# A change to a kernel

A Trainium2 kernel in raw Bass. Each change is traced through the code before it is run; then its result is given, and at the end why.

## The inputs

From the reference program:

~~~python
D_MODEL = 2048
BATCH = 1
SEQ = 256
DEPTH = 1
CONF_WIDTH = D_MODEL // 2
CONF_KERNEL = 31
SCONV_WIDTH = D_MODEL // 2
SCONV_KERNEL = 3
HEAD_DIM = 64
N_Q_HEADS = (D_MODEL // 2) // HEAD_DIM
N_KV_HEADS = 4
Q_WIDTH = N_Q_HEADS * HEAD_DIM
KV_WIDTH = N_KV_HEADS * HEAD_DIM
WINDOW = 128
BLOCK = 128
N_BRANCH = 3
D_FF = 4 * D_MODEL
RMS_EPS = 1e-6
LN_EPS = 1e-5
IN_SPLITS = (CONF_WIDTH, CONF_WIDTH,
             SCONV_WIDTH, SCONV_WIDTH, SCONV_WIDTH,
             Q_WIDTH, KV_WIDTH, KV_WIDTH,
             N_BRANCH * D_MODEL)
IN_WIDTH = sum(IN_SPLITS)
kernel_name = "hybrid_conformer_shortconv_swa_sink_block"
_drawn_inputs = setup_inputs
def setup_inputs(seed: int = 0) -> dict:
    key = jax.random.key(seed)
    ks = jax.random.split(key, 20)
    f32 = jnp.float32
    def nrm(k, shape, scale):
        return jax.random.normal(k, shape, f32) * scale
    return {
        "x": nrm(ks[0], (BATCH, SEQ, D_MODEL), 1.0),
        "norm_mix_g": 1.0 + nrm(ks[1], (DEPTH, D_MODEL), 0.02),
        "w_in": nrm(ks[2], (DEPTH, D_MODEL, IN_WIDTH), D_MODEL ** -0.5),
        "gate_b": nrm(ks[3], (DEPTH, N_BRANCH, D_MODEL), 0.02),
        "conf_dw": nrm(ks[4], (DEPTH, CONF_KERNEL, CONF_WIDTH), CONF_KERNEL ** -0.5),
        "conf_ln_g": 1.0 + nrm(ks[5], (DEPTH, CONF_WIDTH), 0.02),
        "conf_ln_b": nrm(ks[6], (DEPTH, CONF_WIDTH), 0.02),
        "w_conf_out": nrm(ks[7], (DEPTH, CONF_WIDTH, D_MODEL), CONF_WIDTH ** -0.5),
        "sconv_w": nrm(ks[8], (DEPTH, SCONV_KERNEL, SCONV_WIDTH), SCONV_KERNEL ** -0.5),
        "w_sconv_out": nrm(ks[9], (DEPTH, SCONV_WIDTH, D_MODEL), SCONV_WIDTH ** -0.5),
        "sinks": nrm(ks[10], (DEPTH, N_Q_HEADS), 0.5),
        "w_attn_out": nrm(ks[11], (DEPTH, Q_WIDTH, D_MODEL), Q_WIDTH ** -0.5),
        "w_mix_out": nrm(ks[12], (DEPTH, D_MODEL, D_MODEL), D_MODEL ** -0.5),
        "norm_ffn_g": 1.0 + nrm(ks[13], (DEPTH, D_MODEL), 0.02),
        "w_up": nrm(ks[14], (DEPTH, D_MODEL, D_FF), D_MODEL ** -0.5),
        "w_down": nrm(ks[15], (DEPTH, D_FF, D_MODEL), D_FF ** -0.5),
        "final_g": 1.0 + nrm(ks[16], (D_MODEL,), 0.02),
    }
def setup_inputs(seed=0):
    import zlib
    import numpy as np
    out = dict(_drawn_inputs(seed))
    spreads = {}
    factors = {'norm_mix_g': 2.852,
     'gate_b': 8.0,
     'conf_ln_g': 60.392,
     'conf_ln_b': 64.0,
     'sinks': 64.0,
     'norm_ffn_g': 11.644,
     'final_g': 8.469}
    for name, (base, spread) in spreads.items():
        noise = np.random.default_rng([zlib.crc32(name.encode()), seed]).standard_normal(out[name].shape)
        drawn = base * np.exp(spread * noise) if base else spread * noise
        out[name] = __import__('jax').numpy.asarray(drawn.astype(out[name].dtype))
    for name, factor in factors.items():
        out[name] = (out[name] * factor).astype(out[name].dtype)
    return out
~~~

## The kernel

This version passes the check below. Parts that the changes do not touch are left out, as marked.

~~~python
import concourse.bass as bass
from concourse import mybir
from contextlib import ExitStack
F32 = mybir.dt.float32
F32R = mybir.dt.float32r
ACT = mybir.ActivationFunctionType
ALU = mybir.AluOpType
AX = mybir.AxisListType
P = 128
D = 2048
SEQ = 256
FF = 4 * D
NT = D // P
W2 = D // 2
HT = W2 // P
TAPS = 31
TAPS3 = 3
HD = 64
HEADS = W2 // HD
KVH = 4
KVW = KVH * HD
BLK = 128
SC = 3 * BLK
MASKED = -3.0e38
RMS_EPS = 1e-6
LN_EPS = 1e-5
COLS = 256
KT = 4
ROWS = KT * P
RING = 4
LOOKAHEAD = 3
KFULL = D // ROWS
KHALF = W2 // ROWS
DCOLS = 512
DKT = KT * COLS // DCOLS
DROWS = DKT * P
KDOWN = D // DROWS
NBLK = D // DCOLS
# ... lines 39 to 42 left out
PR_GB, PR_G2, PR_G1 = 0, 48, 80
PR_LNG, PR_LNB, PR_W3, PR_DW = 128, 136, 144, 256
PR_A, PR_B = 64, 40
class Phase:
    def __init__(self, name, trips, groups, slab0, group0):
        self.name, self.trips, self.slab0, self.group0 = name, trips, slab0, group0
        self.slabs = []
        for n, size in enumerate(groups):
            self.slabs += [(n, i, size) for i in range(size)]
        self.ngroups = len(groups)
        self.nslabs = len(self.slabs)
        assert self.nslabs % RING == 0
def plan():
# ... lines 56 to 62 stand in the diff
        s, g = s + trips * ph.nslabs, g + trips * ph.ngroups
    for name, trips, groups in (("up", 4, [KFULL] * 2), ("down", NBLK // 2, [KDOWN] * 2)):
        ph = phases[name] = Phase(name, trips, groups, s, g)
        s, g = s + trips * ph.nslabs, g + trips * ph.ngroups
    return phases
PH = plan()
CHUNKS = FF // D
CHUNK_SLABS = sum(PH[name].trips * PH[name].nslabs for name in ("up", "down"))
CHUNK_GROUPS = sum(PH[name].trips * PH[name].ngroups for name in ("up", "down"))
TOTAL = PH["up"].slab0 + CHUNKS * CHUNK_SLABS
CONV_SHORT = dict(enumerate([2, 2, 2, 1, 2, 2, 2, 0, 1, 1, 1, 0]))
CONV_B = dict(enumerate([1, 1, 2, 1, 0, 2, 2, 1, 1, 1, 2, 1]))
AT = {"scores": (2, 4), "top": (2, 4), "exp": ((3, 3), (6, 6)), "norm": (4, 7), "transpose": (6, 9),
# ... lines 76 to 81 stand in the diff
            body(PH[name], c, t)
    body(PH["glu"], 0, 0)
    loop("glu", first=1)
    loop("short")
    body(PH["kv"], 0, 0)
    for t in range(PH["q"].trips):
        body(PH["q"], 0, t)
    body("v tokens", 0, 0)
    loop("B")
# ... lines 91 to 97 stand in the diff
    loop("down", first=1)
    with eng.Fori(1, CHUNKS - 1) as c:
        loop("up", c)
        loop("down", c)
    loop("up", CHUNKS - 1)
    for t in range(PH["down"].trips):
        body(PH["down"], CHUNKS - 1, t)
# ... lines 105 to 110 left out
def build(nc, x, norm_mix_g, w_in, gate_b, conf_dw, conf_ln_g, conf_ln_b, w_conf_out, sconv_w,
          w_sconv_out, sinks, w_attn_out, w_mix_out, norm_ffn_g, w_up, w_down, final_g, out):
    w_in, w_conf_out, w_sconv_out = w_in[0], w_conf_out[0], w_sconv_out[0]
    w_attn_out, w_mix_out, w_up, w_down = w_attn_out[0], w_mix_out[0], w_up[0], w_down[0]
    ctx = ExitStack()
    with ctx:
        def sb(name, shape, dt=F32):
            return ctx.enter_context(nc.sbuf_tensor(name, shape, dt))
        def sem(name):
            return ctx.enter_context(nc.semaphore(name))
# ... lines 121 to 127 stand in the diff
        PADL = TAPS - 1
        GLU_AT = HT * 2 * SEQ
        CONV_AT = GLU_AT + HT * (PADL + SEQ)
        REGION = CONV_AT + HT * SEQ
        region = sb("region", [P, REGION])
        def view(name, whole, offset, shape, dt=F32):
            return nc.alloc_sbuf_tensor_at(name, shape, dt, offset=nc.lookup_mloc(whole).addr + 4 * offset)
        z_c = view("z_c", region, 0, [P, HT, 2, SEQ], F32R)
# ... lines 136 to 148 stand in the diff
        k_dup = sb("k_dup", [P, KVH, SEQ])
        v_tok = sb("v_tok", [P, 2, KVW])
        pair = [sb(f"pair{i}", [P, 2, SEQ]) for i in range(3)]
        second = sb("second", [P, 2, SEQ])
        gate = sb("gate", [P, 2, SEQ])
        gated = sb("gated", [P, 2, (TAPS3 - 1) + SEQ])
        probs = sb("probs", [P, 2, 2, SC])
        probs_t = sb("probs_t", [P, 2, SC])
        q_now = sb("q_now", [P, 2, SEQ])
# ... lines 158 to 160 left out
        ident = sb("ident", [P, P])
        ones = sb("ones", [P, P])
        rstd = sb("rstd", [P, SEQ])
        stat = sb("stat", [P, SEQ])
        par = sb("par", [P, 512])
        sinkb = sb("sinkb", [P, HEADS])
        top = sb("top", [P, 2, 2, 2])
        neg_top = sb("neg_top", [P, 2, 2, 2])
        sink_d = sb("sink_d", [P, 2, 2, 2])
        sink_e = sb("sink_e", [P, 2, 2, 2])
# ... lines 171 to 177 stand in the diff
        hi_done, lo_done, slab_used = sem("hi_done"), sem("lo_done"), sem("slab_used")
        half_copied, half_sum, evac_done = sem("half_copied"), sem("half_sum"), sem("evac_done")
        zeroed, consts, par_t, par_ok = sem("zeroed"), sem("consts"), sem("par_t"), sem("par_ok")
        warm, rows_g_in, rows_in = sem("warm"), sem("rows_g_in"), sem("rows_in")
        x_in = [sem(f"x_in{i}") for i in range(4)]
        x_t, x_copied, x_hi, x_hi2, h_lo, x_sq = (sem(n) for n in ("x_t", "x_copied", "x_hi", "x_hi2", "h_lo", "x_sq"))
        fold1, stat1, var1, root1, rstd1 = sem("fold1"), sem("stat1"), sem("var1"), sem("root1"), sem("rstd1")
        glu_sig, glu_done, gated_done, short_step, z_b_f, z_b_hi, z_b_lo = (sem(n) for n in (
            "glu_sig", "glu_done", "gated_done", "short_step", "z_b_f", "z_b_hi", "z_b_lo"))
        conv_a, conv_b, conv_c = sem("conv_a"), sem("conv_b"), sem("conv_c")
        k_in, v_t, v_copied = sem("k_in"), sem("v_t"), sem("v_copied")
        q_ready, v_ready, s_ready, masked, top_step, exp_done, norm_step, t_ready, t_copied, o_ready, o_step = (
            sem(n) for n in ("q_ready", "v_ready", "s_ready", "masked", "top_step", "exp_done", "norm_step",
# ... lines 191 to 200 stand in the diff
        def both(t2):
# ... lines 202 to 214 stand in the diff
                if ph.name in ("B", "C", "A"):
                    b = {"A": 0, "B": 1, "C": 2}[ph.name]
                    col = t * (2 * COLS) + (n // 2) * COLS
                    if n % 2:
                        w = (w_conf_out, w_sconv_out, w_attn_out)[b]
                    else:
                        w, col = w_in, col + (C_G + b * D)
                    row = i * ROWS
# ... lines 223 to 241 stand in the diff
                    sp.dma_start(w_raw[:, k % RING], w[bass.ds(row, ROWS), bass.ds(col, COLS)]
                                 .rearrange("(a p) n -> p a n", p=P)).then_inc(raw_full[k % RING], 16)
            def trip(ph, c, t):
                if ph == "v tokens":
                    return
                for k in range(ph.nslabs):
                    if ph.name == "glu" and isinstance(t, int) and t == 0 and k == 1:
# ... lines 249 to 252 left out
                    if ph.name == "q" and k == 2 and t == 0:
                        sp.wait_ge(evac_done, PH["kv"].group0 + 1)
                        for half in range(2):
                            for odd in range(2):
                                sp.dma_start(k_dup[half * HD:(half + 1) * HD, odd:KVH:2, :],
                                             pair[0][odd * HD:(odd + 1) * HD, :, :]).then_inc(k_in, 16)
                    load_slab(ph, c, t, k)
                    if ph.name == "up" and isinstance(c, int) and c == 0 and isinstance(t, int) and t == 0 and k == 4:
                        sp.wait_ge(evac_done, PH["mix"].group0)
# ... lines 262 to 276 left out
            for i in range(4):
                b, cols = i % 2, slice((i // 2) * W2, (i // 2 + 1) * W2)
# ... lines 279 to 282 left out
        def _(pool):
# ... lines 284 to 295 left out
            def square(i):
# ... lines 297 to 299 left out
            def add(i):
# ... lines 301 to 314 left out
        def _(act):
# ... lines 316 to 325 left out
            def start_pair(i):
# ... lines 327 to 330 left out
                act.activation(h_hl[:, 2 * i, 0, :], res[:, 2 * i, :], ACT.Copy,
                               scale=par[:, PR_G1 + 2 * i:PR_G1 + 2 * i + 1]).then_inc(x_hi, 1)
# ... lines 333 to 349 left out
            def exps(t, p, e):
                act.wait_ge(top_step, t * 10 + 5 * p + 5)
                for b, cols in ((0, slice(0, BLK)), (1, slice(BLK, SC))):
                    act.activation(probs[:, p, e, cols], probs[:, p, e, cols], ACT.Exp,
                                   bias=neg_top[:, p, e, b:b + 1],
                                   accum_out=denom[:, p, e, b:b + 1]).then_inc(exp_done, 1)
                if e == 1:
                    act.activation(sink_e[:, p], sink_d[:, p], ACT.Exp).then_inc(exp_done, 1)
            def copy_t(t, p):
# ... lines 359 to 361 left out
                for e in range(2):
                    act.activation(probs_t[:, e, :], aux[2 + e][:, 0:SC], ACT.Copy).then_inc(t_copied, 1)
            def ln_square(i):
                act.wait_ge(ln_v, 6 + i)
                act.activation(glu[:, 4 * i:4 * i + 4, 0:SEQ], conv[:, 4 * i:4 * i + 4, :], ACT.Square).then_inc(ln_act, 1)
            def ln_root():
                act.wait_ge(ln_v, 12)
                act.activation(stat[:, :], stat[:, :], ACT.Sqrt).then_inc(ln_act, 1)
            def ln_sigmoid(part):
                for j in range(4 * part, 4 * part + 4):
                    act.wait_ge(ln_v, 14 + j)
                    act.activation(glu[:, j, 0:SEQ], conv[:, j, :], ACT.Sigmoid,
                                   bias=par[:, PR_LNB + j:PR_LNB + j + 1]).then_inc(ln_act, 1)
            def ln_hi(i):
                act.wait_ge(ln_v, 25 + 4 * i)
# ... lines 377 to 382 stand in the diff
                for k in range(ph.nslabs):
                    hi(ph, c, t, k)
                    n, i, size = ph.slabs[k]
                    ends = i == size - 1
                    g = group_of(ph, c, t, n)
                    if ph.name == "B":
                        if k == 0:
                            act.wait_ge(evac_done, PH["q"].group0 + 4)
                            act.activation(q_now[:, :, :], q_t[:, bass.ds(t * 2, 2), :], ACT.Copy,
                                           scale=float(HD) ** -0.5).then_inc(q_ready, 1)
                            act.wait_ge(k_in, 64)
                            act.activation(k_now[:, :, :], k_dup[:, bass.ds(t, 1), :], ACT.Copy).then_inc(q_ready, 1)
# ... lines 395 to 400 left out
                    if ends and ph.name not in ("mix", "down"):
# ... lines 402 to 405 left out
                        act.activation(second[:, :, :], acc[:, b:b + 2, SEQ:], ACT.Copy).then_inc(half_copied, 1)
                    if ph.name == "glu":
                        if isinstance(t, int) and t == 0 and k == 5:
                            act.wait_ge(var1, 1)
                            act.activation(rstd[:, :], stat[:, :], ACT.Sqrt).then_inc(root1, 1)
                        if ends and n == 1:
                            act.wait_ge(evac_done, g + 1)
                            act.activation(gate[:, :, :], pair[1][:, :, :], ACT.Sigmoid).then_inc(glu_sig, 1)
                    if ph.name == "short" and ends and n == 2:
                        act.wait_ge(z_b_f, t + 1)
                        act.activation(z_ba[:, bass.ds(t * 2, 2), 0, :], pair[2][:, :, :], ACT.Copy).then_inc(z_b_hi, 1)
                    if ph.name in ("B", "C", "A") and n % 2 and i == 0:
                        gates(ph, t, n - 1, {"A": 0, "B": 1, "C": 2}[ph.name])
                    if ph.name == "C" and t * ph.nslabs + k in LN:
                        step, *part = LN[t * ph.nslabs + k]
                        step(*part)
                    if ph.name == "A" and ends and n % 2 == 1:
                        j = t * 2 + n // 2
# ... lines 424 to 444 stand in the diff
                            act.activation(m_hl[:, bass.ds(j * 2, 2), 0, :], pair[n][:, :, :], ACT.Copy).then_inc(hid_hi, 1)
                    if ph.name == "down" and isinstance(c, int) and c == CHUNKS - 1 and ends:
                        j = 2 * t + n
                        act.wait_ge(half_sum, g + 1)
                        act.wait_ge(evac_done, g + 1)
                        for b in range(2):
# ... lines 451 to 457 stand in the diff
            act.wait_ge(rstd3, 1)
            act.wait_ge(y_gain, 8)
            for i in range(2):
                act.activation(yg_tok[:, 1, i * W2:(i + 1) * W2], yg_tok[:, 1, i * W2:(i + 1) * W2], ACT.Copy,
                               scale=tok_stat[:, 2, 1:2]).then_inc(scaled[1], 1)
        @block.vector
        def _(dve):
            def lo(ph, c, t, k):
# ... lines 466 to 470 left out
                dve.tensor_tensor(w_lo[:, q], w_raw[:, q], w_hi[:, q].bitcast(F32), ALU.subtract).then_inc(lo_done, 1)
            def prologue(s):
                dve.wait_ge(hi_done, s + 1)
                dve.tensor_tensor(w_lo[:, s], w_raw[:, s], w_hi[:, s].bitcast(F32), ALU.subtract).then_inc(lo_done, 1)
# ... lines 475 to 498 left out
            def mean_eps(dst, src, scale, eps, done):
                dve.tensor_scalar(dst, src, scale, eps, ALU.mult, ALU.add).then_inc(done, 1)
            def tap(tile, k, step, at):
                w = par[:, bass.ds(tile * TAPS + (PR_DW + k), 1)]
                src = glu[:, bass.ds(tile, 1), k:k + SEQ]
                dst = conv[:, bass.ds(tile, 1), :]
# ... lines 505 to 582 left out
            def ln_silu(part):
                for j in range(4 * part, 4 * part + 4):
                    dve.wait_ge(ln_act, 4 + j)
                    dve.scalar_tensor_tensor(conv[:, j, :], conv[:, j, :], par[:, PR_LNB + j:PR_LNB + j + 1],
                                             glu[:, j, 0:SEQ], ALU.add, ALU.mult).then_inc(ln_v, 1)
            def ln_lo(part):
                dve.wait_ge(ln_act, 12 + part)
                tiles = slice(4 * part, 4 * part + 4)
                dve.tensor_tensor(z_ba[:, tiles, 1, :], conv[:, tiles, :],
                                  z_ba[:, tiles, 0, :].bitcast(F32), ALU.subtract).then_inc(ln_v, 1)
# ... lines 593 to 599 left out
                    tap(tile, k, conv_c, done_c[0] - 1)
                    done_c[0] += 1
            def taps_b(t, k, part):
                if CONV_B[k] > part:
                    m = TAPS_SHORT + part + sum(CONV_B[m] for m in range(k))
# ... lines 605 to 610 stand in the diff
                    dve.tensor_copy(v_tok[:, :, :].rearrange("p b n -> p (b n)"), aux[2][:, :]).then_inc(v_copied, 1)
                    return
                for k in range(ph.nslabs):
                    if ph.name == "B":
                        for p in range(2):
                            if k == AT["norm"][p]:
                                normalise(t, p)
                        if k == 0:
                            dve.wait_ge(v_copied, 1)
                            dve.wait_ge(consts, 5)
                            for half in range(2):
                                dve.tensor_copy(v_now[:, :, half * HD:(half + 1) * HD],
                                                v_tok[:, :, bass.ds(t * HD, HD)]).then_inc(v_ready, 1)
# ... lines 624 to 627 left out
                    if ph.name == "glu" and isinstance(t, int) and t == 0:
                        if k == 3:
                            dve.wait_ge(stat1, 1)
                            mean_eps(stat[:, :], aux[2][:, 0:SEQ], 1.0 / D, RMS_EPS, var1)
                            dve.wait_ge(root1, 1)
                            dve.reciprocal(rstd[:, :], rstd[:, :]).then_inc(rstd1, 1)
# ... lines 634 to 649 stand in the diff
                            dve.wait_ge(glu_done, 4)
                            dve.wait_ge(par_ok, 6)
                        first = sum(CONV_SHORT[m] for m in range(k))
                        for m in range(first, first + CONV_SHORT[k]):
                            tap(t, m, conv_a, t * TAPS_SHORT + m)
                        if k in (8, 9, 10):
                            m = k - 8
                            for e in range(2):
                                src = gated[:, e, m:m + SEQ]
                                w = par[:, bass.ds(t * 2 + (PR_W3 + m * HT + e), 1)]
                                if m == 0:
                                    dve.wait_ge(gated_done, t + 1)
                                    dve.tensor_scalar(pair[1][:, e, :], src, w, None, ALU.mult).then_inc(short_step, 1)
                                else:
                                    dve.wait_ge(short_step, t * 6 + (2 * (m - 1) + e + 1))
                                    dve.scalar_tensor_tensor(pair[1][:, e, :], src, w, pair[1][:, e, :], ALU.mult,
                                                             ALU.add).then_inc(short_step, 1)
# ... lines 667 to 677 left out
                    if ph.name == "C":
# ... lines 679 to 681 left out
                        if at in LN:
                            step, *part = LN[at]
                            step(*part)
                    if not ends:
                        continue
                    dve.wait_ge(slab_used, s + 1)
                    halves = [acc[:, bank(ph, n):bank(ph, n) + 2, i * SEQ:(i + 1) * SEQ] for i in range(2)]
                    def total(dst, scale):
                        dve.wait_ge(half_copied, copies(ph, c, t, n))
# ... lines 691 to 700 stand in the diff
                            dve.wait_ge(glu_sig, t + 1)
                            dve.tensor_tensor(glu[:, bass.ds(t * 2, 2), PADL:PADL + SEQ], pair[0][:, :, :],
                                              gate[:, :, :], ALU.mult).then_inc(glu_done, 1)
                    elif ph.name == "short":
                        total(pair[n][:, :, :], both(rstd))
                        dve.wait_ge(evac_done, g + 1)
                        if n == 1:
                            dve.tensor_tensor(gated[:, :, TAPS3 - 1:], pair[0][:, :, :], pair[1][:, :, :],
                                              ALU.mult).then_inc(gated_done, 1)
                        if n == 2:
                            dve.wait_ge(short_step, t * 6 + 6)
                            dve.tensor_tensor(pair[2][:, :, :], pair[2][:, :, :], pair[1][:, :, :], ALU.mult).then_inc(z_b_f, 1)
                            dve.wait_ge(z_b_hi, t + 1)
                            dve.tensor_tensor(z_ba[:, bass.ds(t * 2, 2), 1, :], pair[2][:, :, :],
                                              z_ba[:, bass.ds(t * 2, 2), 0, :].bitcast(F32), ALU.subtract).then_inc(z_b_lo, 1)
# ... lines 716 to 720 left out
                    elif ph.name in ("B", "C", "A"):
                        j = t * 2 + n // 2
                        first = {"B": 0, "C": 16, "A": 32}[ph.name]
                        dve.wait_ge(gate_sig, j * 2 + (first + 2))
# ... lines 725 to 729 left out
                        else:
                            total(pair[1][:, :, :], gate[:, :, :])
                            dve.wait_ge(evac_done, g + 1)
                            dve.tensor_tensor(m, m, pair[1][:, :, :], ALU.add).then_inc(m_sum, 1)
                        if ph.name == "A":
# ... lines 735 to 753 stand in the diff
                        dve.wait_ge(evac_done, g + 1)
                        dve.scalar_tensor_tensor(pair[n][:, :, :], pair[n][:, :, :], 0.0, pair[n][:, :, :], ALU.max,
                                                 ALU.mult).then_inc(hid_f, 1)
                        dve.wait_ge(hid_hi, c * 8 + j + 1)
                        dve.tensor_tensor(m_hl[:, bass.ds(j * 2, 2), 1, :], pair[n][:, :, :],
                                          m_hl[:, bass.ds(j * 2, 2), 0, :].bitcast(F32), ALU.subtract).then_inc(hid_lo, 1)
# ... lines 760 to 781 stand in the diff
            dve.reciprocal(tok_stat[:, 2, :], tok_stat[:, 1, :]).then_inc(rstd3, 1)
            dve.wait_ge(rstd3, 1)
            dve.wait_ge(y_gain, 2 * NBLK)
            for i in range(2):
                dve.tensor_scalar(yg_tok[:, 0, i * W2:(i + 1) * W2], yg_tok[:, 0, i * W2:(i + 1) * W2],
                                  tok_stat[:, 2, 0:1], None, ALU.mult).then_inc(scaled[0], 1)
        @block.tensor
        def _(pe):
            def products(ph, c, t, k, act_hl):
                n, i, size = ph.slabs[k]
                s, g, q = slab_of(ph, c, t, k), group_of(ph, c, t, n), k % RING
                pe.wait_ge(lo_done, s + 1)
                if i == 0 and not (isinstance(g, int) and g < 2):
                    pe.wait_ge(evac_done, g - 1)
                b = bank(ph, n)
# ... lines 797 to 814 stand in the diff
                if i == 0:
                    pe.wait_ge(evac_done, g - 1)
                b = bank(ph, n)
                hi, lo = wide_rows(w_hi[:, q]), wide_rows(w_lo[:, q])
                for a in range(DKT):
                    kt = i * DKT + a
                    first, final = kt == 0, kt == size * DKT - 1
                    for m in range(2):
                        h_h, h_l = (m_hl[:, kt, h, m * P:(m + 1) * P] for h in range(2))
                        pe.matmul(acc[:, b + m, :], h_h, hi[:, a, :], start=first, stop=False)
                        pe.matmul(acc[:, b + m, :], h_h, lo[:, a, :], start=False, stop=False)
                        last = pe.matmul(acc[:, b + m, :], h_l, hi[:, a, :], start=False, stop=final)
                last.then_inc(slab_used, 1)
            def transposed(dst, src):
                return pe.transpose(dst, src, ident[0:src.shape[0], 0:src.shape[0]])
            def sum_over_partitions(src_done, value, done):
                pe.wait_ge(src_done, value)
                pe.matmul(aux[2][:, 0:SEQ], ones[:, :], stat[:, :] if src_done is not fold1 else merged[:, 0, :],
                          start=True, stop=True).then_inc(done, 1)
            pe.wait_ge(consts, 2)
            pe.wait_ge(rows_g_in, 16)
            transposed(aux[3][:, PR_G1:PR_G1 + NT], rows_g[:, :]).then_inc(par_t, 1)
            def transpose_x(i):
                if i % 2 == 0:
                    pe.wait_ge(x_in[i // 2], 16)
                if i >= 3:
                    pe.wait_ge(x_copied, i - 2)
# ... lines 842 to 848 stand in the diff
            def parameters():
                pe.wait_ge(rows_in, 7 * 16)
                transposed(aux[3][:, 0:PR_A], rows_a[:, :])
                transposed(aux[3][:, PR_LNG:PR_LNG + PR_B], rows_b[:, :])
                for j in range(HT):
                    at = PR_DW + j * TAPS
                    last = transposed(aux[3][:, at:at + TAPS], dw_rows[:, j * P:(j + 1) * P])
                last.then_inc(par_t, 1)
            def scores(t, p):
# ... lines 858 to 862 left out
                for b, cols in ((0, slice(0, BLK)), (1, slice(BLK, SC))):
                    for e in range(2):
                        part = slice(e * HD, (e + 1) * HD)
                        last = pe.matmul(aux[e][:, cols], q_now[part, p, b * BLK:(b + 1) * BLK],
# ... lines 867 to 869 left out
            def transposes(t, p):
                pe.wait_ge(norm_step, t * 12 + 6 * p + 6)
                for e in range(2):
                    for b in range(3):
                        cols = slice(b * BLK, (b + 1) * BLK)
                        last = transposed(aux[2 + e][:, cols], probs[:, p, e, cols])
                last.then_inc(t_ready, 1)
            def values(t, p):
# ... lines 878 to 880 left out
                for e in range(2):
# ... lines 882 to 884 left out
                    last = pe.matmul(aux[p][:, at + BLK:at + SEQ], v_now[:, 1, :], probs_t[:, e, 2 * BLK:], start=False, stop=True)
                last.then_inc(o_ready, 1)
            OPERAND = {"B": z_ba, "C": z_c, "A": z_ba}
            def trip(ph, c, t):
                if ph == "v tokens":
                    pe.wait_ge(evac_done, PH["kv"].group0 + 2)
                    for b in range(2):
                        for e in range(2):
                            last = transposed(aux[2][:, b * KVW + e * P:b * KVW + (e + 1) * P],
# ... lines 894 to 896 left out
                for k in range(ph.nslabs):
                    n, i, size = ph.slabs[k]
                    operand = h_hl
# ... lines 900 to 916 left out
                    if ph.name in ("B", "C", "A") and n % 2:
                        operand = OPERAND[ph.name]
                        if ph.name == "B":
                            pe.wait_ge(z_b_lo, 4)
                        elif ph.name == "C":
                            pe.wait_ge(o_step, 32)
                        else:
                            pe.wait_ge(ln_v, 31)
                    if ph.name == "C" and t * ph.nslabs + k == 28:
                        sum_over_partitions(ln_v, 4, ln_pe)
# ... lines 927 to 953 stand in the diff
def kernel(**inputs):
    import numpy as np
    import concourse.bacc as bacc
    from concourse.bass_utils import run_bass_kernel_spmd
# ... lines 958 to 967 left out
~~~

## The check

Each version is built for the chip and then run in the instruction-level simulator with its race detector on. The run must end, and the outputs must be finite and agree with the reference within bounds. A version can fail by a data race, a semaphore race, a deadlock, NaN or inf, wrong values, a read of memory that it has not written, or a refusal by the build. The simulator fills memory that was never written with NaN and refuses most reads of bytes that still belong to an earlier tile.

## Change 1, to the kernel above

~~~diff
--- before.py
+++ after.py
@@ -56,7 +56,7 @@
     rows = [("glu", 4, [KFULL] * 2), ("short", 4, [KFULL] * 3), ("kv", 1, [KFULL] * 2),
             ("q", 2, [KFULL] * 2),
             ("B", 4, [KFULL, KHALF] * 2), ("C", 4, [KFULL, KHALF] * 2), ("A", 4, [KFULL, KHALF] * 2),
-            ("mix", 4, [KFULL] * 2)]
+            ("mix", NBLK // 2, [KDOWN] * 2)]
     phases, s, g = {}, 0, 0
     for name, trips, groups in rows:
         ph = phases[name] = Phase(name, trips, groups, s, g)
@@ -76,6 +76,7 @@
       "copy": (6, 9), "values": (8, 11), "out": 10}
 TAPS_SHORT, TAPS_B = sum(CONV_SHORT.values()), sum(CONV_B.values())
 assert TAPS_SHORT + TAPS_B == TAPS
+MIX_T = 2
 def walk(eng, body):
     def loop(name, c=0, first=0):
         with eng.Fori(first, PH[name].trips) as t:
@@ -91,7 +92,8 @@
     for t in range(PH["C"].trips):
         body(PH["C"], 0, t)
     loop("A")
-    loop("mix")
+    for t in range(PH["mix"].trips):
+        body(PH["mix"], 0, t)
     body(PH["up"], 0, 0)
     loop("up", first=1)
     body(PH["down"], 0, 0)
@@ -121,7 +123,7 @@
         w_raw = sb("w_raw", [P, RING, KT, COLS])
         w_hi = sb("w_hi", [P, RING, KT, COLS], F32R)
         w_lo = sb("w_lo", [P, RING, KT, COLS], F32R)
-        res = sb("res", [P, NT, SEQ])
+        y_tok = sb("y_tok", [P, 2, D])
         h_hl = sb("h_hl", [P, NT, 2, SEQ], F32R)
         z_ba = sb("z_ba", [P, HT, 2, SEQ], F32R)
         merged = sb("merged", [P, NT, SEQ])
@@ -136,13 +138,12 @@
         glu = view("glu", region, GLU_AT, [P, HT, PADL + SEQ])
         conv = view("conv", region, CONV_AT, [P, HT, SEQ])
         m_hl = view("m_hl", region, 0, [P, NT, 2, SEQ], F32R)
-        x_tok = view("x_tok", region, 0, [P, 2, D])
+        res = view("res", region, 0, [P, NT, SEQ])
         dw_rows = view("dw_rows", region, GLU_AT, [TAPS, W2])
         rows_g = view("rows_g", region, CONV_AT, [NT, P])
         rows_a = view("rows_a", region, CONV_AT + P, [PR_A, P])
         rows_b = view("rows_b", region, CONV_AT + 2 * P, [PR_B, P])
-        y_tok = view("y_tok", merged, 0, [P, 2, D])
-        yg_tok = view("yg_tok", res, 0, [P, 2, D])
+        yg_tok = view("yg_tok", merged, 0, [P, 2, D])
         gf_row = view("gf_row", z_ba, 0, [P, D])
         square = view("square", z_ba, D, [P, DCOLS])
         q_t = sb("q_t", [P, HT, SEQ])
@@ -171,7 +172,8 @@
         denom = sb("denom", [P, 2, 2, 2])
         rdenom = sb("rdenom", [P, 2, 2, 2])
         tok_stat = sb("tok_stat", [P, 4, 2])
-        part_sq = sb("part_sq", [P, 2, NBLK])
+        part_sq = sb("part_sq", [P, 2, 2, NBLK])
+        mix_stat = sb("mix_stat", [P, 4, 2])
         acc = ctx.enter_context(nc.psum_tensor("acc", [P, 8, 512], F32))
         aux = [acc[:, 4 + i, :] for i in range(4)]
         raw_full = [sem(f"raw_full{i}") for i in range(RING)]
@@ -191,10 +193,11 @@
                              "t_ready", "t_copied", "o_ready", "o_step"))
         ln_v, ln_pe, ln_act = sem("ln_v"), sem("ln_pe"), sem("ln_act")
         gate_sig, m_sum, m_hi, m_lo = sem("gate_sig"), sem("m_sum"), sem("m_hi"), sem("m_lo")
-        r_hi, r_sq, r_lo, r_sum = sem("r_hi"), sem("r_sq"), sem("r_lo"), sem("r_sum")
-        fold2, stat2, var2, root2, rstd2 = sem("fold2"), sem("stat2"), sem("var2"), sem("root2"), sem("rstd2")
+        r_t, r_hi, r_sq, r_lo = sem("r_t"), sem("r_hi"), sem("r_sq"), sem("r_lo")
+        sum2, var2, root2, inv2, diag2, stat2, rstd2 = (sem(n) for n in (
+            "sum2", "var2", "root2", "inv2", "diag2", "stat2", "rstd2"))
         hid_f, hid_hi, hid_lo = sem("hid_f"), sem("hid_hi"), sem("hid_lo")
-        gf_in, y_t, y_copied, y_sq, y_gain = sem("gf_in"), sem("y_t"), sem("y_copied"), sem("y_sq"), sem("y_gain")
+        gf_in, y_sq, y_gain = sem("gf_in"), sem("y_sq"), sem("y_gain")
         sum3, var3, root3, rstd3, stored = (sem(n) for n in ("sum3", "var3", "root3", "rstd3", "stored"))
         scaled = [sem("scaled0"), sem("scaled1")]
         block = ctx.enter_context(nc.Block())
@@ -202,13 +205,15 @@
             return t2[:, None, :].to_broadcast((P, 2, SEQ))
         def wide_rows(slab):
             return slab.rearrange("p (k b) n -> p k (b n)", k=DKT)
+        def mix_t(tile):
+            return aux[tile // 2 % 4][:, tile % 2 * SEQ:(tile % 2 + 1) * SEQ]
         def bank(ph, n):
             return 2 * n if ph.ngroups == 3 else 2 * (n % 2)
         @block.sync
         def _(sp):
             def load_x(i):
                 cols = slice(i * D // 4, (i + 1) * D // 4)
-                sp.dma_start(x_tok[:, :, cols], x[0][:, cols].rearrange("(b p) n -> p b n", p=P)).then_inc(x_in[i], 16)
+                sp.dma_start(y_tok[:, :, cols], x[0][:, cols].rearrange("(b p) n -> p b n", p=P)).then_inc(x_in[i], 16)
             def load_slab(ph, c, t, k):
                 n, i, _ = ph.slabs[k]
                 s = slab_of(ph, c, t, k)
@@ -223,19 +228,19 @@
                 else:
                     w, starts = {"glu": (w_in, (C_AVAL, C_AGATE)), "short": (w_in, (C_C, C_BH, C_B)),
                                  "kv": (w_in, (C_K, C_V)), "q": (w_in, (C_Q, C_Q + COLS)),
-                                 "mix": (w_mix_out, (0, COLS)), "up": (w_up, (0, COLS)),
+                                 "mix": (w_mix_out, (0, DCOLS)), "up": (w_up, (0, COLS)),
                                  "down": (w_down, (0, DCOLS))}[ph.name]
-                    step = DCOLS * 2 if ph.name == "down" else COLS * (1 if ph.name in ("glu", "short") else 2)
+                    step = DCOLS * 2 if ph.name in ("mix", "down") else COLS * (1 if ph.name in ("glu", "short") else 2)
                     col = t * step + starts[n]
-                    row = i * ROWS
+                    row = i * (DROWS if ph.name in ("mix", "down") else ROWS)
                     if ph.name == "up":
                         col = c * D + col
                     if ph.name == "down":
-                        row = c * D + i * DROWS
+                        row = c * D + row
                 shared = ph.name in ("B", "A")
                 if not (isinstance(s, int) and s < RING or shared and k == 4):
                     sp.wait_ge(lo_done, s + (shared and k == 3) - (RING - 1))
-                if ph.name == "down":
+                if ph.name in ("mix", "down"):
                     sp.dma_start(wide_rows(w_raw[:, k % RING]), w[bass.ds(row, DROWS), bass.ds(col, DCOLS)]
                                  .rearrange("(a p) n -> p a n", p=P)).then_inc(raw_full[k % RING], 16)
                 else:
@@ -377,6 +382,13 @@
                 act.activation(z_ba[:, 4 * i:4 * i + 4, 0, :], conv[:, 4 * i:4 * i + 4, :], ACT.Copy).then_inc(ln_act, 1)
             LN = {30: (ln_square, 0), 31: (ln_square, 1), 36: (ln_root,), 39: (ln_sigmoid, 0), 41: (ln_sigmoid, 1),
                   43: (ln_hi, 0), 44: (ln_hi, 1)}
+            def mix_hi(j):
+                for m in range(4):
+                    tile = 4 * j + m
+                    if m % 2 == 0:
+                        act.wait_ge(r_t, 2 * j + m // 2 + 1)
+                    act.activation(h_hl[:, tile, 0, :], mix_t(tile), ACT.Copy,
+                                   scale=par[:, PR_G2 + tile:PR_G2 + tile + 1]).then_inc(r_hi, 1)
             def trip(ph, c, t):
                 if ph == "v tokens":
                     return
@@ -424,21 +436,22 @@
                         act.wait_ge(m_sum, j + 9)
                         act.activation(m_hl[:, bass.ds(j * 2, 2), 0, :], merged[:, bass.ds(j * 2, 2), :],
                                        ACT.Copy).then_inc(m_hi, 1)
+                    if ph.name == "mix" and i == MIX_T and t * 2 + n > 0:
+                        mix_hi(t * 2 + n - 1)
                     if ph.name == "mix" and ends:
                         j = t * 2 + n
+                        act.wait_ge(half_sum, g + 1)
                         act.wait_ge(evac_done, g + 1)
-                        for e in range(2):
-                            act.activation(h_hl[:, bass.ds(j * 2 + e, 1), 0, :], res[:, bass.ds(j * 2 + e, 1), :], ACT.Copy,
-                                           scale=par[:, bass.ds(j * 2 + (PR_G2 + e), 1)]).then_inc(r_hi, 1)
-                        act.activation(pair[n][:, :, :], res[:, bass.ds(j * 2, 2), :], ACT.Square).then_inc(r_sq, 1)
+                        for b in range(2):
+                            if j or b:
+                                act.wait_ge(r_sq, 2 * j + b)
+                            act.activation(square[:, :], y_tok[:, b, j * DCOLS:(j + 1) * DCOLS], ACT.Square,
+                                           accum_out=part_sq[:, 0, b, j:j + 1]).then_inc(r_sq, 1)
                     if ph.name == "up":
-                        if isinstance(c, int) and c == 0 and isinstance(t, int) and t == 0:
-                            act.wait_ge(y_t, k + 1)
-                            act.activation(y_tok[:, :, 2 * k * P:(2 * k + 2) * P],
-                                           aux[k % 2][:, :].rearrange("p (b n) -> p b n", b=2), ACT.Copy).then_inc(y_copied, 1)
-                        if isinstance(t, int) and t == 0 and k == 2:
+                        if isinstance(c, int) and c == 0 and isinstance(t, int) and t == 0 and k == 1:
+                            mix_hi(NBLK - 1)
                             act.wait_ge(var2, 1)
-                            act.activation(rstd[:, :], stat[:, :], ACT.Sqrt).then_inc(root2, 1)
+                            act.activation(mix_stat[:, 2, :], mix_stat[:, 1, :], ACT.Sqrt).then_inc(root2, 1)
                         if ends:
                             j = t * 2 + n
                             act.wait_ge(hid_f, c * 8 + j + 1)
@@ -451,7 +464,7 @@
                             if j or b:
                                 act.wait_ge(y_sq, 2 * j + b)
                             act.activation(square[:, :], y_tok[:, b, j * DCOLS:(j + 1) * DCOLS], ACT.Square,
-                                           accum_out=part_sq[:, b, j:j + 1]).then_inc(y_sq, 1)
+                                           accum_out=part_sq[:, 1, b, j:j + 1]).then_inc(y_sq, 1)
             walk(act, trip)
             act.wait_ge(var3, 1)
             act.activation(tok_stat[:, 1, :], tok_stat[:, 0, :], ACT.Sqrt).then_inc(root3, 1)
@@ -605,6 +618,12 @@
                     if m == TAPS_SHORT:
                         dve.wait_ge(conv_a, 4 * TAPS_SHORT)
                     tap(t, m, conv_b, None if m == TAPS_SHORT else t * TAPS_B + (m - TAPS_SHORT))
+            def mix_lo(j):
+                for m in range(4):
+                    tile = 4 * j + m
+                    dve.wait_ge(r_hi, tile + 1)
+                    dve.scalar_tensor_tensor(h_hl[:, tile, 1, :], mix_t(tile), par[:, PR_G2 + tile:PR_G2 + tile + 1],
+                                             h_hl[:, tile, 0, :].bitcast(F32), ALU.mult, ALU.subtract).then_inc(r_lo, 1)
             def trip(ph, c, t):
                 if ph == "v tokens":
                     dve.wait_ge(v_t, 1)
@@ -634,16 +653,25 @@
                             dve.wait_ge(rstd1, 1)
                         if k == 5:
                             parameters()
-                    if ph.name == "up" and isinstance(t, int) and t == 0:
+                    if ph.name == "mix" and i == MIX_T and t * 2 + n > 0:
+                        mix_lo(t * 2 + n - 1)
+                    if ph.name == "up" and isinstance(c, int) and c == 0 and isinstance(t, int) and t == 0:
                         if k == 0:
-                            dve.wait_ge(r_sum, 9)
-                            dve.tensor_tensor(stat[:, :], pair[2][:, 0, :], pair[2][:, 1, :], ALU.add).then_inc(fold2, 1)
+                            dve.wait_ge(r_sq, 2 * NBLK)
+                            dve.reduce_sum(mix_stat[:, 0, :], part_sq[:, 0, :, :], AX.X).then_inc(sum2, 1)
+                            dve.wait_ge(sum2, 1)
+                            mean_eps(mix_stat[:, 1, :], mix_stat[:, 0, :], 1.0 / D, RMS_EPS, var2)
                         if k == 1:
+                            mix_lo(NBLK - 1)
+                            dve.wait_ge(root2, 1)
+                            dve.reciprocal(mix_stat[:, 3, :], mix_stat[:, 2, :]).then_inc(inv2, 1)
+                            dve.wait_ge(inv2, 1)
+                            for b in range(2):
+                                dve.tensor_scalar(stat[:, b * P:(b + 1) * P], ident[:, :], mix_stat[:, 3, b:b + 1], None,
+                                                  ALU.mult).then_inc(diag2, 1)
+                        if k == 3:
                             dve.wait_ge(stat2, 1)
-                            mean_eps(stat[:, :], aux[2][:, 0:SEQ], 1.0 / D, RMS_EPS, var2)
-                        if k == 2:
-                            dve.wait_ge(root2, 1)
-                            dve.reciprocal(rstd[:, :], rstd[:, :]).then_inc(rstd2, 1)
+                            dve.tensor_copy(rstd[:, :], aux[0][:, 0:SEQ]).then_inc(rstd2, 1)
                             dve.wait_ge(rstd2, 1)
                     if ph.name == "short":
                         if k == 0:
@@ -691,10 +719,6 @@
                         dve.tensor_tensor(dst, halves[0], second[:, :, :], ALU.add).then_inc(half_sum, 1)
                         dve.wait_ge(half_sum, g + 1)
                         dve.tensor_tensor(dst, dst, scale, ALU.mult).then_inc(evac_done, 1)
-                    def add_total(dst):
-                        dve.tensor_tensor(dst, halves[0], dst, ALU.add).then_inc(half_sum, 1)
-                        dve.wait_ge(half_sum, g + 1)
-                        dve.tensor_tensor(dst, halves[1], dst, ALU.add).then_inc(evac_done, 1)
                     if ph.name in ("glu", "kv"):
                         total(pair[n][:, :, :], both(rstd))
                         if ph.name == "glu" and n == 1:
@@ -735,19 +759,6 @@
                             dve.wait_ge(m_hi, j + 1)
                             dve.tensor_tensor(m_hl[:, bass.ds(j * 2, 2), 1, :], m,
                                               m_hl[:, bass.ds(j * 2, 2), 0, :].bitcast(F32), ALU.subtract).then_inc(m_lo, 1)
-                    elif ph.name == "mix":
-                        j = t * 2 + n
-                        r = res[:, bass.ds(j * 2, 2), :]
-                        add_total(r)
-                        for e in range(2):
-                            dve.wait_ge(r_hi, j * 2 + (e + 1))
-                            dve.scalar_tensor_tensor(h_hl[:, bass.ds(j * 2 + e, 1), 1, :], res[:, bass.ds(j * 2 + e, 1), :],
-                                                     par[:, bass.ds(j * 2 + (PR_G2 + e), 1)],
-                                                     h_hl[:, bass.ds(j * 2 + e, 1), 0, :].bitcast(F32),
-                                                     ALU.mult, ALU.subtract).then_inc(r_lo, 1)
-                        dve.wait_ge(r_sq, j + 1)
-                        dve.wait_ge(r_sum, j + 1)
-                        dve.tensor_tensor(pair[2][:, :, :], pair[2][:, :, :], pair[n][:, :, :], ALU.add).then_inc(r_sum, 1)
                     elif ph.name == "up":
                         j = t * 2 + n
                         total(pair[n][:, :, :], both(rstd))
@@ -760,22 +771,18 @@
                     else:
                         j = t * 2 + n
                         cols = bass.ds(j * DCOLS, DCOLS)
-                        if isinstance(c, int) and c == 0 and isinstance(t, int) and t == 0 and n == 0:
-                            dve.wait_ge(y_copied, NT // 2)
                         for b, done in ((0, half_sum), (1, evac_done)):
                             dve.tensor_tensor(y_tok[:, b, cols], acc[:, bank(ph, n) + b, :], y_tok[:, b, cols],
                                               ALU.add).then_inc(done, 1)
-                        if isinstance(c, int) and c == CHUNKS - 1:
+                        if ph.name == "down" and isinstance(c, int) and c == CHUNKS - 1:
                             dve.wait_ge(gf_in, 16)
                             for b, done in ((0, half_sum), (1, evac_done)):
                                 dve.wait_ge(done, g + 1)
                                 dve.tensor_tensor(yg_tok[:, b, cols], y_tok[:, b, cols], gf_row[:, cols],
                                                   ALU.mult).then_inc(y_gain, 1)
-                if ph.name == "C" and t == PH["C"].trips - 1:
-                    dve.memset(pair[2][:, :, :], 0.0).then_inc(r_sum, 1)
             walk(dve, trip)
             dve.wait_ge(y_sq, 2 * NBLK)
-            dve.reduce_sum(tok_stat[:, 3, :], part_sq[:, :, :], AX.X).then_inc(sum3, 1)
+            dve.reduce_sum(tok_stat[:, 3, :], part_sq[:, 1, :, :], AX.X).then_inc(sum3, 1)
             dve.wait_ge(sum3, 1)
             mean_eps(tok_stat[:, 0, :], tok_stat[:, 3, :], 1.0 / D, RMS_EPS, var3)
             dve.wait_ge(root3, 1)
@@ -797,18 +804,22 @@
                 for a in range(KT):
                     kt = i * KT + a
                     first, final = kt == 0, kt == size * KT - 1
-                    for m in range(2):
-                        w_h, w_l = (w[:, q, a, m * P:(m + 1) * P] for w in (w_hi, w_lo))
-                        wide = (acc[:, b + m, :], w_h, act_hl[:, kt, :, :].rearrange("p h n -> p (h n)"))
-                        narrow = (acc[:, b + m, 0:SEQ], w_l, act_hl[:, kt, 0, :])
-                        if first:
-                            pe.matmul(*wide, start=True, stop=False)
-                            last = pe.matmul(*narrow, start=False, stop=False)
-                        else:
-                            pe.matmul(*narrow, start=False, stop=False)
-                            last = pe.matmul(*wide, start=False, stop=final)
+                    wide = [(acc[:, b + m, :], w_hi[:, q, a, m * P:(m + 1) * P],
+                             act_hl[:, kt, :, :].rearrange("p h n -> p (h n)")) for m in range(2)]
+                    narrow = [(acc[:, b + m, 0:SEQ], w_lo[:, q, a, m * P:(m + 1) * P],
+                               act_hl[:, kt, 0, :]) for m in range(2)]
+                    if first:
+                        for m in range(2):
+                            pe.matmul(*wide[m], start=True, stop=False)
+                        for m in range(2):
+                            last = pe.matmul(*narrow[m], start=False, stop=False)
+                    else:
+                        for m in range(2):
+                            pe.matmul(*narrow[m], start=False, stop=False)
+                        for m in range(2):
+                            last = pe.matmul(*wide[m], start=False, stop=final)
                 last.then_inc(slab_used, 1)
-            def products_down(ph, c, t, k):
+            def products_as(ph, c, t, k):
                 n, i, size = ph.slabs[k]
                 s, g, q = slab_of(ph, c, t, k), group_of(ph, c, t, n), k % RING
                 pe.wait_ge(lo_done, s + 1)
@@ -842,7 +853,7 @@
                 for e in range(2):
                     for b in range(2):
                         last = transposed(aux[i % 3][:, e * SEQ + b * P:e * SEQ + (b + 1) * P],
-                                          x_tok[:, b, (2 * i + e) * P:(2 * i + e + 1) * P])
+                                          y_tok[:, b, (2 * i + e) * P:(2 * i + e + 1) * P])
                 last.then_inc(x_t, 1)
             for i in range(6):
                 transpose_x(i)
@@ -927,27 +938,35 @@
                     if ph.name == "C" and t * ph.nslabs + k == 36:
                         sum_over_partitions(ln_v, 11, ln_pe)
                     if ph.name == "mix":
-                        operand = m_hl
-                        pe.wait_ge(m_lo, 2 * (i + 1))
+                        pe.wait_ge(m_lo, i + 1)
+                        if i == MIX_T and t * 2 + n > 0:
+                            transpose_mix(t * 2 + n - 1)
                     if ph.name == "up":
                         pe.wait_ge(r_lo, KT * (i + 1))
-                        if isinstance(t, int) and t == 0 and k == 2:
-                            sum_over_partitions(fold2, 1, stat2)
                         if isinstance(c, int) and c == 0 and isinstance(t, int) and t == 0:
-                            transpose_res(k)
+                            if k == 1:
+                                transpose_mix(NBLK - 1)
+                            if k == 3:
+                                spread_rstd()
                     if ph.name == "down":
                         pe.wait_ge(hid_lo, c * 8 + (i + 1))
-                        products_down(ph, c, t, k)
+                    if ph.name in ("mix", "down"):
+                        products_as(ph, c, t, k)
                     else:
                         products(ph, c, t, k, operand)
-            def transpose_res(j):
+            def transpose_mix(j):
+                pe.wait_ge(evac_done, PH["mix"].group0 + j + 1)
                 if j >= 2:
-                    pe.wait_ge(y_copied, j - 1)
-                for e in range(2):
+                    pe.wait_ge(r_lo, 4 * (j - 1))
+                for m in range(4):
+                    tile = 4 * j + m
                     for b in range(2):
-                        last = transposed(aux[j % 2][:, b * 2 * P + e * P:b * 2 * P + (e + 1) * P],
-                                          res[:, 2 * j + e, b * P:(b + 1) * P])
-                last.then_inc(y_t, 1)
+                        last = transposed(mix_t(tile)[:, b * P:(b + 1) * P], y_tok[:, b, tile * P:(tile + 1) * P])
+                    if m % 2:
+                        last.then_inc(r_t, 1)
+            def spread_rstd():
+                pe.wait_ge(diag2, 2)
+                pe.matmul(aux[0][:, 0:SEQ], ones[:, :], stat[:, :], start=True, stop=True).then_inc(stat2, 1)
             walk(pe, trip)
 _INS = ["x", "norm_mix_g", "w_in", "gate_b", "conf_dw", "conf_ln_g", "conf_ln_b", "w_conf_out", "sconv_w",
         "w_sconv_out", "sinks", "w_attn_out", "w_mix_out", "norm_ffn_g", "w_up", "w_down", "final_g"]
~~~

### Trace

1. The hunks in order.
- Plan: mix goes from 4 trips of two 4-slab groups to NBLK//2 trips of two KDOWN groups. MIX_T = 2. The mix loop is unrolled.
- Buffers: y_tok is its own buffer, and x is loaded into it. res is a view of region at 0, yg_tok a view of merged. part_sq doubles and mix_stat is added.
- Semaphores: r_sum, fold2, y_t, y_copied go; r_t, sum2, inv2, diag2 come.
- mix_t maps tiles to aux. SP loads mix slabs wide.
- ACT: mix_hi, squares of y_tok, the new root2.
- DVE: mix_lo, mean, inverse, diagonal, rstd copy; mix joins the down evacuation; the pair[2] memset goes.
- PE: products are regrouped over m; products_as also serves mix; transpose_mix and spread_rstd are new.

2. Plan numbers. DKT = 4*256/512 = 2, DROWS = 256, KDOWN = 8, NBLK = 4. Mix has 2 trips of 16 slabs, 32 as before, and 16 % RING = 0. Groups drop from 8 to 4. Later slab0 and group0 come from `plan()`, and CHUNK_GROUPS is unaffected. The helper behind `copies(ph, c, t, n)` is left out, so its dependence on the mix group count is not visible.

3. Space. y_tok takes 2*2048*4 = 16384 bytes, the same as old res. Printed buffers: slabs 49152, y_tok 16384, h_hl 32768, z_ba 16384, merged 16384, region 8432*4 = 33728, giving 164800. Adding q_t 8192, k_dup 4096, v_tok 2048, pair 6144, second and gate 4096, gated 2064, probs 6144, probs_t 3072, q_now 2048 gives 202704. ident, ones, rstd, stat and par add 5120, giving 207824; small ones add about 400. k_now and v_now are declared in the unseen lines, so the total cannot be formed. 208 KiB is 212992. Growth is 32 bytes for part_sq and 32 for mix_stat, so a new refusal is unlikely. The semaphore count for the changed lines is 14 before and 14 after.

4. Aliases. res covers region floats 0 to 4095; z_c covers the same span, dw_rows starts at 4096, and rows_g at CONV_AT = 6384. Could z_c in B overwrite res while it is read? The printed ACT reader builds h_hl, which glu products need, and statistics pass through fold1 and stat1 into rstd. B comes long after. After the prologue no printed line reads res. yg_tok on merged is first written in the last down chunk, after m_hl was built from merged.
square sits at z_ba floats 2048 to 2559. A reads z_ba, but the first mix square waits `evac_done, g + 1`, behind all A products on PE. gf_row uses floats 0 to 2047, disjoint.

5. Mix products. Group j = 2t+n loads columns t*1024 + n*512 = 512j and rows 256i. Slab i holds kt = 2i and 2i+1. `pe.wait_ge(m_lo, i + 1)` is right because each m_lo step covers two tiles: i=0 needs 1, i=7 needs 8, and A gives 8. Stationary `m_hl[:, kt, h, m*P:(m+1)*P]` gives tokens of block m in bank b+m. DVE adds `acc[:, bank + b, :]` to `y_tok[:, b, cols]`, where x has the same token layout. Values agree. x_in reaches DVE through PE and the following chain.

6. Bank reuse in acc. The last A group uses banks 2,3, mix group 0 uses 0,1, and each first slab waits `evac_done, g - 1`. The regrouped `products` keeps per bank the sequence wide(start), narrow, then narrow, wide, with stop on the last wide. Different m means different banks, so no start bit clears another sum.

7. Does transpose_mix read y_tok block 0 too early? It waits only evac_done, while block 0 is written by the op that increments half_sum. That op is directly before the evac_done op on DVE. VectorE is strict FIFO per the Trainium skill's "TensorE: Matmul & The Clock Gate", so the later op starts second. The skill does not plainly say its completion covers the earlier write. ACT waits both counters before its squares; PE does not. The gap is small: the second op is a full 512-column add, and PE acts only after it completes. It remains a mild doubt.

8. mix_t reuse. j=0: tiles 0..3 in aux 0,1. j=1: aux 2,3. j=2: aux 0,1 after `r_lo >= 4`. j=3: aux 2,3 after `r_lo >= 8`. r_lo follows r_hi, so both readers have finished. r_t rises twice per group; ACT waits 2j+1 and 2j+2. At j=3 these are 7 and 8, matching. mix_hi scales by PR_G2+tile, and mix_lo multiplies and subtracts the high part, the right split. One PSUM input and one SBUF input is legal for DVE.

9. Same-bank access. Tiles 0 and 1 share aux[0]. After tile 0, ACT increments r_hi and starts reading tile 1, while DVE, released by `r_hi >= 1`, reads tile 0. Nothing orders these two reads. "PSUM — Partial Sum Buffer" says ScalarE-read with VectorE-read in one bank and quadrant collides on silicon, even at disjoint columns. As a data race it has no write. Whether the detector counts read with read is not settled by the printed code; it is the main risk. PE meanwhile writes only other banks, so no PE write meets a reader.

10. Progress in mix. For j=1, slab 2: PE has run slabs 0 and 1, waits evac_done for group 0 and transposes. ACT at its slab 2 waits r_t, DVE waits r_hi. PE needs lo_done only for slabs already passed. The wait cycle is absent provided hi and lo precede the printed block; ACT prints `hi(ph, c, t, k)` first, and DVE's lo call is left out.

11. Up, first trip. DVE k=0 waits r_sq 8, given by ACT at the ends of four groups. reduce_sum takes [P,2,4] to [P,2]; part_sq[:,0] is written in full. PE at k=0 needs r_lo 4, at k=1 r_lo 8, and then transposes j=3 before its products. ACT k=1 gives r_hi 16, waits var2 (sent at DVE k=0) and gives root2. DVE k=1 finishes r_lo 16, then inverse and two diag2. PE k=3 needs r_lo 16 and diag2 2, writes aux[0] (its tiles 8,9 consumed by r_lo 12), and DVE k=3 copies it before the group's `total`. Ones times diagonal gives each token's factor on all partitions. Old readers of rstd are earlier on DVE.

12. y_tok in down. DVE writes columns 0 to 511 after down products, later on PE than every transpose; ACT's squares were waited through r_sq 8. The removed y_copied wait had its producer removed too. The pair[2] memset served only r_sum.

13. Weighing. Arithmetic, counts and aliases close. Nothing certain on every schedule appears. The riskiest new access is the PE read and rewrite around mix_t; the reuse is closed by `pe.wait_ge(r_lo, 4 * (j - 1))`. The unordered ACT and DVE reads of one aux bank come first among possible faults, then the half_sum omission. A pass is forecast, with a bank conflict as the alternative.

Verdict before the run: it passes the check (chance of passing: 70 in 100).

### Result

The version failed with a data race.

~~~text
PsumBankConflict: PSUM bank conflict (core 0): DVE READ(acc) and the earlier Activation READ(acc) both use PSUM bank 4, partitions 0-31, and nothing orders them: the earlier instruction is Activation instruction #499 and engine DVE is only synchronized with Activation instructions through #498.
Prior Instruction I-2390 : ACT Activation out=[dt.float32r@h_hl_set+512:[[8192, 128], [1, 256]]] in=[dt.float32@acc_set+2304:[[4096, 128], [1, 256]], 0, dt.float32@par_set+49:[[512, 128], [1, 1]], 0] func=ActivationFunctionType.Copy  update:S[r_hi]++1
Current Instruction I-5095 : DVE TensorScalarPtr wait:S[r_hi]>=1 out=[dt.float32r@h_hl_set+256:[[8192, 128], [1, 256]]] in=[dt.float32@acc_set+2048:[[4096, 128], [1, 256]], dt.float32@par_set+48:[[512, 128], [1, 1]], dt.float32@h_hl_set:[[8192, 128], [1, 256]]] op0=AluOpType.mult reverse0=False op1=AluOpType.subtract reverse1=False apply_transpose=False is_tensor_scalar_addr=False is_scalar_tensor_tensor=True is_tensor_tensor_scan=False negate_second_output=False  update:S[r_lo]++1
~~~

## Trying a fix

Step 9 found it: instruction #499 is `mix_hi` reading tile 1 at column 2304 of bank 4, and I-5095 is `mix_lo` reading tile 0 at column 2048, released by `r_hi>=1`. DVE must wait until ACT has read both tiles of the bank.

~~~diff
--- before.py
+++ after.py
@@ -622,5 +622,5 @@
                 for m in range(4):
                     tile = 4 * j + m
-                    dve.wait_ge(r_hi, tile + 1)
+                    dve.wait_ge(r_hi, tile // 2 * 2 + 2)
                     dve.scalar_tensor_tensor(h_hl[:, tile, 1, :], mix_t(tile), par[:, PR_G2 + tile:PR_G2 + tile + 1],
                                              h_hl[:, tile, 0, :].bitcast(F32), ALU.mult, ALU.subtract).then_inc(r_lo, 1)
~~~

Tiles 0 and 1 now wait for `r_hi` 2, tiles 2 and 3 for 4, up to 16 for the last pair, so ACT has left each bank before DVE reads it. `mix_hi` waits only on `r_t`, so no cycle forms. PE rewrites a bank after the matching `r_lo` count. The run had passed PE's reads of `y_tok` for group 0, which eases step 7's doubt. The later up and down phases remain untested. Chance of passing: 85 in 100.

The patched version passed the check.

The pass confirms that the wait closes the bank conflict and that no further fault shows up in the simulator; the patched version was not run on a chip. The offsets 2304 and 2048 in the message count from the start of `acc`; inside bank 4 the two tiles start at columns 256 and 0. The patch cures the fault. It gives up only the overlap of DVE's read of an even tile with ACT's read of the odd tile beside it; the two engines can still work in different banks.

## Why change 1 failed

The deciding rule is on the Trainium skill's page "PSUM — Partial Sum Buffer": two engines may not use one bank and quadrant together, even for two reads. Before the change both engines read `res` in SBUF, where that rule does not apply.

A chip would be exposed too: the page measured ScalarE-read against VectorE-read raising `PSUM_COLLISION` on 20/20 executes, mostly with wrong data. This kernel on a chip was not run.

The trace in hindsight. Step 9 found the exact pair and cited the page, then let it go with "As a data race it has no write" and "Whether the detector counts read with read is not settled". The result files this PSUM bank conflict as a data race, and the cited page includes reads against reads. That page was reason enough to forecast a failure.

Step 13 then said "Nothing certain on every schedule appears". The missing order is fixed in the code, so a checker of ordering meets it whatever the timing.

Step 7's doubt, PE waiting on `evac_done` but not `half_sum`, is not what the message names. The patched version keeps those lines unchanged; its pass does not settle the chip. The byte sums, the 14 semaphores and the `r_t`, `r_lo` and `r_sq` counts recount correctly.

To carry over. When a change moves data that two engines use from SBUF to PSUM, check that any two accesses by different engines to one bank and quadrant are ordered, one way or the other, reads included, even when they touch different tiles.
